# A change to a kernel

A Trainium2 kernel in raw Bass. Each change is traced through the code before it is run; then its result is given, and at the end why.

## The inputs

From the reference program:

~~~python
D_MODEL = 2048
BATCH = 1
SEQ = 256
DEPTH = 1
D_MIX = D_MODEL
C_CONV = D_MIX // 2
HEAD_DIM = 64
N_HEADS = (D_MIX - C_CONV) // HEAD_DIM
N_KV = 2
GROUP = N_HEADS // N_KV
ATTN_W = N_HEADS * HEAD_DIM
KV_W = N_KV * HEAD_DIM
CONV_WIDTH = 31
WINDOW = 128
BLOCK = 128
LN_EPS = 1e-5
NEG_INF = -1e30
DEEPNORM_ALPHA = (2 * DEPTH) ** 0.25
DEEPNORM_BETA = (8 * DEPTH) ** -0.25
SPLIT_SIZES = (C_CONV, C_CONV, C_CONV, ATTN_W, KV_W, KV_W, ATTN_W)
D_IN = sum(SPLIT_SIZES)
SPLIT_POINTS = tuple(int(p) for p in np.cumsum(SPLIT_SIZES)[:-1])
MEM_LEN = 256
EPS = 1e-6
NEG = -1e30
BIG = 1e30
NSA_HEADS = 8
NSA_KV_HEADS = 2
NSA_GROUP = NSA_HEADS // NSA_KV_HEADS
NSA_DK = 128
NSA_DV = 128
CMP_LEN = 32
CMP_STRIDE = 16
CMP_HIDDEN = 256
SEL_BLOCK = 64
SEL_TOP = 16
WINDOW_2 = 512
NSA_QBLOCK = 64
GLA_HEADS = 4
GLA_DK = 128
GLA_DV = 256
GLA_GATE_RANK = 16
GLA_GATE_NORM = 16.0
GLA_CHUNK = 64
D_MIX_2 = NSA_HEADS * NSA_DV + GLA_HEADS * GLA_DV
MEM_HEADS = 4
MEM_DH = 128
def setup_inputs(seed=0):
    out = dict(first_inputs(seed))
    for name, value in second_inputs(seed + 1).items():
        if name != "x":
            out[name + "_2"] = value
    return out
def setup_inputs(seed=0):
    import zlib
    import numpy as np
    out = dict(_drawn_inputs(seed))
    spreads = {}
    factors = {'b_in': 7.48,
     'conv_b': 6.968,
     'conv_ln_g': 2.712,
     'conv_ln_b': 8.0,
     'sinks': 8.0,
     'g_q_2': 2.92,
     'g_kc_2': 7.798,
     'g_ks_2': 5.559,
     'g_kw_2': 5.297,
     'b_gk_2': 3.714,
     'g_gla_out_2': 3.132,
     'g_cross_2': 8.0,
     'g_mem_2': 8.0,
     'g_cq_2': 8.0,
     'g_ck_2': 8.0,
     'g_ffn_2': 8.0}
    for name, (base, spread) in spreads.items():
        noise = np.random.default_rng([zlib.crc32(name.encode()), seed]).standard_normal(out[name].shape)
        drawn = base * np.exp(spread * noise) if base else spread * noise
        out[name] = jnp.asarray(drawn.astype(out[name].dtype))
    for name, factor in factors.items():
        out[name] = (out[name] * factor).astype(out[name].dtype)
    return out
~~~

## The kernel

This version passes the check below. Parts that the changes do not touch are left out, as marked.

~~~python
from contextlib import ExitStack
import concourse.bass as bass
from concourse import mybir
P = 128
ALU = mybir.AluOpType
ACT = mybir.ActivationFunctionType
F32 = mybir.dt.float32
F32R = mybir.dt.float32r
I32 = mybir.dt.int32
U8 = mybir.dt.uint8
AX_X = mybir.AxisListType.X
T = 256
# ... lines 13 to 15 left out
NG = 512
STEP = 2
CHUNK = 4
LEAD = 3
NSLOT = 4
NRAW = 4
# ... lines 22 to 43 left out
def stack_kernel(nc, a, out):
    w_in, w_out, w_in2, w_out2 = a["w_in"][0], a["w_out"][0], a["w_in_2"][0], a["w_out_2"][0]
    groups = []
    def group(name, w, col, n, kt=KT, k0=0, x0=0, opens=True, closes=True, tiles=None, starts=(True, True)):
        tiles = list(range(x0, x0 + kt)) if tiles is None else tiles
        starts = [opens and st for st in starts]
        groups.append(dict(name=name, w=w, col=col, n=n, kt=kt, k0=k0, x0=x0, opens=opens, closes=closes, tiles=tiles,
                           starts=starts, ns=kt // STEP))
    SEVEN = (0, 1, 2, 3, 4, 5, 6)
    TILES7 = tuple(range(8, 12))
    rest = [k for k in range(KT) if k not in TILES7]
    def seven_products(name, w, cols_):
        groups.append(dict(name=name, w=w, cols=cols_, n=NG, kt=0, opens=False, closes=False, ns=len(SEVEN) + 1))
    def output_groups(name, w):
        for j in range(2):
            group(f"{name}{j}first", w, NG * j, NG, kt=KT // 2, closes=False)
# ... lines 60 to 63 left out
    for j in range(2):
        group(f"cm{j}first", w_in, T * j, 512, kt=CHUNK, closes=False)
    for j in range(2):
        group(f"cm{j}", w_in, T * j, 512, kt=KT - CHUNK, k0=CHUNK, x0=CHUNK, opens=False)
    for name, col, n in (("q0", 3 * C, 512), ("q1", 3 * C + 512, 512), ("kv", 4 * C, 256),
# ... lines 69 to 71 left out
        group(name, w_in, col, n)
    output_groups("wo", w_out)
    group("mk", a["w_ck_2"][0], 0, NG)
    for name, col, n in (("ncmp", 1024, 512), ("nq0", 0, 512), ("nq1", 512, 512), ("nslc", 1536, 512),
# ... lines 76 to 78 left out
        group(name, w_in2, col, n)
# ... lines 80 to 85 left out
    PARTS = ((0, 6), (6, 5))
    for part, (g0, n) in enumerate(PARTS):
        for j in range(g0, g0 + n):
            if j >= 1:
                seven_products(f"fs{j}", a["w_gu_2"][0], (NG * j, FF + NG * j))
# ... lines 91 to 95 left out
        if part == 0:
            for j in range(4):
                group(f"fd{part}{j}", a["w_down_2"][0], NG * j, NG, kt=4 * n, k0=4 * g0)
        else:
            early, late = 4 * (n - 1), 4
            group("fd10first", a["w_down_2"][0], 0, NG, kt=early, k0=4 * g0, closes=False)
            group("fd11first", a["w_down_2"][0], NG, NG, kt=late, k0=4 * g0, closes=False)
            group("fd10", a["w_down_2"][0], 0, NG, kt=late, k0=4 * g0 + early, x0=early, opens=False)
            group("fd11", a["w_down_2"][0], NG, NG, kt=early, k0=4 * g0 + late, x0=late, opens=False)
            for j in (2, 3):
                group(f"fd{part}{j}", a["w_down_2"][0], NG * j, NG, kt=4 * n, k0=4 * g0)
    down = (("fd00", "fd01", "fd02", "fd03"), ("fd10first", "fd11first", "fd10", "fd11", "fd12", "fd13"))
    at_step = opened = 0
    G = {g["name"]: g for g in groups}
    for i, g in enumerate(groups):
        g["i"], g["s0"] = i, at_step
        at_step += g["ns"]
        if "cols" in g:
# ... lines 114 to 117 left out
        else:
            first_half = G[g["name"] + "first"]
# ... lines 120 to 125 left out
    for g in groups:
        if "cols" in g:
            g["c0"] = len(chunks)
            for col, done in zip(g["cols"], (6, 7)):
                src = g["w"].rearrange("(k p) n -> p k n", p=P)[:, TILES7[0]:TILES7[0] + CHUNK, col:col + NG]
                chunks.append(dict(src=src, n=NG, k=CHUNK, step=g["s0"], group=g, done=g["s0"] + done))
        for c in range(g["kt"] // CHUNK):
            k = g["k0"] + CHUNK * c
            if g["name"][:2] in ("fg", "fu"):
                k = g["tiles"][CHUNK * c]
            if g["w"] is w_out:
                k = (k + KT // 2) % KT
            src = g["w"].rearrange("(k p) n -> p k n", p=P)[:, k:k + CHUNK, g["col"]:g["col"] + g["n"]]
            chunks.append(dict(src=src, n=g["n"], k=CHUNK, step=g["s0"] + 2 * c, group=g, done=g["s0"] + 2 * c + 2))
            if g["name"].startswith("cm"):
                chunks[-1]["halves"] = [g["w"][:, h * C:(h + 1) * C].rearrange("(k p) n -> p k n", p=P)[
                    :, k:k + CHUNK, g["col"]:g["col"] + T] for h in range(2)]
            g.setdefault("c0", len(chunks) - 1)
            for i, (name, j) in enumerate(compress_after):
                if g["s0"] + STEP * c == G[name]["s0"] + j // STEP * STEP + 4:
                    chunks.append(dict(src=compress_src[i], n=256, k=8, step=None, group=None, direct=i))
    direct_chunks = [i for i, c in enumerate(chunks) if c["step"] is None]
    chunk_of_step, half_of_step, product_of, sums_before = {}, {}, {}, {}
    for i, c in enumerate(chunks):
        if c["step"] is not None and "cols" not in c["group"]:
            for h in range(2):
                chunk_of_step[c["step"] + h], half_of_step[c["step"] + h] = i, h
# ... lines 153 to 163 stand in the diff
    with ExitStack() as ctx:
        def sem(name):
            return ctx.enter_context(nc.semaphore(name))
        def place(name, kib, shape, dt=F32):
            return nc.alloc_sbuf_tensor_at(name, shape, dt, offset=int(kib * KIB))
# ... lines 169 to 173 left out
        raw = put("raw", 0, [P, NRAW, CHUNK * NG])
        hi = put("hi", 32, [P, NSLOT, STEP * NG], F32R)
        lo = put("lo", 48, [P, NSLOT, STEP * NG], F32R)
# ... lines 177 to 191 left out
        cols = const("cols", [P, 197])
# ... lines 193 to 207 left out
        ps_g = [[ctx.enter_context(nc.psum_tensor(f"ps_g{p}{t}", [P, NG], F32)) for t in range(TT)]
                for p in range(2)]
        ps_m = [ctx.enter_context(nc.psum_tensor(f"ps_m{i}", [P, NG], F32)) for i in range(4)]
        s_raw = [sem(f"raw_landed{i}") for i in range(NRAW)]
        s_first = [sem(f"first_k_tiles_landed{k}") for k in range(STEP)]
# ... lines 213 to 217 left out
        s_lo = sem("lo_ready")
# ... lines 219 to 236 left out
        def wait_raw(e, chunk, later=None):
            turns = 0 if later is None else plus(later, 16 * later[1] // (CHUNK // STEP * NRAW))
            in_halves = sum("halves" in ch for ch in chunks[chunk % NRAW:chunk + 1:NRAW])
            e.wait_ge(s_raw[chunk % NRAW], 16 * (chunk // NRAW + 1 + in_halves) + turns)
        def step_view(buf, s):
            n = step_cols[s]
# ... lines 243 to 250 stand in the diff
            return 2 if s + 1 in nulls else 1
        def pair_of(g):
            return g["pair"]
        def evacuated(e, g, later=None):
            e.wait_ge(s_free[pair_of(g)], TT * (g["turn"] + 1) + plus(later, TT))
        def psum_ready(e, g, later=None):
            e.wait_ge(s_used, g["s0"] + g["ns"] + plus_steps(later))
# ... lines 258 to 270 left out
        def build_pe(pe, name, src, before=None, only=None, later=None):
            u0, n = builds[name]
            turn = UNITS_GU if name.startswith("gu") else 4
            for u in (range(n) if only is None else only):
                if u0 + u >= turn:
                    pe.wait_ge(s_xl, u0 + u - turn + 1 + plus(later, UNITS_GU))
                    if before is not None:
                        before(u)
                elif before is not None:
                    before(u)
# ... lines 281 to 285 left out
        def build_act(act, name, dst, gain=None, before=None, only=None, later=None, offset=None):
            n = builds[name][1]
            for u in (range(n) if only is None else only):
                act.wait_ge(s_xt, by_pe[name] + u + 1 + plus(later, UNITS_GU))
                if before is not None:
                    before(u)
# ... lines 292 to 303 left out
        def build_dve(dve, name, dst_hi, dst_lo, gain=None, only=None, later=None):
            u0, n = builds[name]
            for u in (range(n) if only is None else only):
                dve.wait_ge(s_xh, u0 + u + 1 + plus(later, UNITS_GU))
                bank = build_bank(name, u)
                if gain is None:
                    dve.tensor_tensor(dst_lo(2 * u, 2).rearrange("p k t -> p (k t)"), bank[:],
                                      dst_hi(2 * u, 2).rearrange("p k t -> p (k t)").bitcast(F32),
                                      ALU.subtract).then_inc(s_xl, 1)
                else:
                    for k in range(2):
                        last = dve.scalar_tensor_tensor(
                            out=dst_lo(2 * u + k, 1).rearrange("p k t -> p (k t)"), in0=bank[:, k * T:(k + 1) * T],
                            scalar=gain(2 * u + k), in1=dst_hi(2 * u + k, 1).rearrange("p k t -> p (k t)").bitcast(F32),
                            op0=ALU.mult, op1=ALU.subtract)
# ... lines 319 to 329 left out
        def gemm(pe, g, j, opH, opL, before=None, later=None, used=1, each=None):
# ... lines 331 to 333 left out
            if before is not None:
                before(j)
            pe.wait_ge(s_hi, s + 1 + plus_steps(later))
            pe.wait_ge(s_lo, s + 1 + plus_steps(later))
            n = g["n"]
            for k in range(STEP):
                wh = step_view(hi, s)[:, k * n:(k + 1) * n]
                wl = step_view(lo, s)[:, k * n:(k + 1) * n]
                kk = STEP * j + k
# ... lines 343 to 346 left out
                for t in range(TT):
                    first = g["starts"][t] and here == 0
# ... lines 349 to 351 left out
                    pe.matmul(dst, xh, wh, start=first, stop=False)
# ... lines 353 to 356 left out
        def gemm_half(pe, g, j, opH, opL, t):
            s = g["s0"] + j
            pe.wait_ge(s_hi, s + 1)
            pe.wait_ge(s_lo, s + 1)
            n = g["n"]
            for k in range(STEP):
                wh = step_view(hi, s)[:, k * n:(k + 1) * n]
                wl = step_view(lo, s)[:, k * n:(k + 1) * n]
                kk = STEP * j + k
# ... lines 366 to 372 left out
        def gemm_T(pe, g, j, before=None):
# ... lines 374 to 376 left out
            if before is not None:
                before(j)
            n = g["n"]
            for k in range(STEP):
# ... lines 381 to 383 left out
                elif s > 0 and k == 0 or s == 0:
                    pe.wait_ge(s_hi, s + 1)
                    pe.wait_ge(s_lo, s + 1)
                kk = STEP * j + k
                first, final = g["opens"] and kk == 0, g["closes"] and kk == g["kt"] - 1
                kk += g["x0"]
                for ct in range(n // P):
# ... lines 391 to 393 left out
                    pe.matmul(dst, wh, aH[:, kk, :], start=first and ct % 2 == 0, stop=False)
# ... lines 395 to 397 left out
        def split_hi(act, s, later=None):
# ... lines 399 to 402 left out
                    act.wait_ge(s_first[k], 32)
                    act.copy(step_view(hi, s)[:, k * NG:(k + 1) * NG], raw_view(s)[:, k * NG:(k + 1) * NG]).then_inc(done, 1)
                return
            wait_raw(act, chunk_of_step[s], later)
            if s >= NSLOT:
# ... lines 408 to 413 stand in the diff
                return
            if s == 0:
                for k, made, done in ((0, s_first_hi, s_first_lo), (1, s_hi, s_lo)):
                    c = slice(k * NG, (k + 1) * NG)
                    dve.wait_ge(made, 1)
                    dve.tensor_tensor(step_view(lo, s)[:, c], raw_view(s)[:, c], step_view(hi, s)[:, c].bitcast(F32),
                                      ALU.subtract).then_inc(done, 1)
                return
            dve.wait_ge(s_hi, s + 1 + plus_steps(later))
            if s >= NSLOT:
                dve.wait_ge(s_used, s - NSLOT + 1 + plus_steps(later))
            dve.tensor_tensor(step_view(lo, s), raw_view(s), step_view(hi, s).bitcast(F32),
# ... lines 426 to 448 stand in the diff
            i = bias_groups.index(name)
            e.wait_ge(s_bias[i % 2], 16 * (i // 2 + 1))
            return bias[:, i % 2, :G[name]["n"]]
        q_sb = put("q_sb", 112, [P, TT, C])
        qT = put("qT", 120, [P, 8, T])
# ... lines 454 to 542 left out
        pT2 = [put(f"pT2_{i}", at, [P, 6, P]) for i, at in enumerate((200.75, 182.75))]
# ... lines 544 to 598 left out
        sg = put("sg", 160, [P, TT, NG])
        hn = put("hn", 164, [P, TT, NG])
# ... lines 601 to 607 left out
        fB = [put("fB0", 184, [P, TT, NG]), put("fB1", 197.75, [P, TT, NG])]
        fT = [put("fT0", 188, [P, 4, T]), put("fT1", 192, [P, 4, T])]
        tsH = put("tsH", 192, [P, 4, STEP, P], F32R)
        tsL = put("tsL", 196, [P, 4, STEP, P], F32R)
        ts = put("ts", 200, [P, 4, STEP, P])
# ... lines 613 to 618 stand in the diff
        s_q1 = sem("first_product_copied")
        s_q = sem("product_banks_evacuated")
        s_sg = sem("gates_through_silu")
        s_fb = sem("ffn_blocks_transposed")
        s_fw = [sem(f"ffn_blocks_stored{i}") for i in range(2)]
# ... lines 624 to 703 left out
        def _(sp):
            def load(c, src=None, later=None):
                ch = chunks[c]
                if c >= NRAW:
                    old = chunks[c - NRAW]
                    if old["step"] is None:
                        sp.wait_ge(s_direct, old["direct"] + 1)
                    else:
                        sp.wait_ge(s_lo, old["done"])
                dst = raw[:, c % NRAW, :ch["k"] * ch["n"]].rearrange("p (k n) -> p k n", k=ch["k"])
                if "halves" in ch:
                    for ks, landed in (((0, 1), s_first[0]), ((1, STEP), s_first[1]), ((STEP, CHUNK), s_raw[0])
                                       ) if c == 0 else (((0, CHUNK), s_raw[c % NRAW]),):
# ... lines 717 to 719 left out
                else:
                    sp.dma_start(dst, ch["src"] if src is None else src).then_inc(s_raw[c % NRAW], 16)
            for c, ch in enumerate(chunks[:G["fg0"]["c0"]]):
                g = ch["group"]
                if g is not None and g["name"] == "q0" and c == g["c0"]:
                    sp.dma_start(mem_rows[:], a["mem_2"][0].rearrange("(t p) d -> p t d", p=P)).then_inc(s_memr, 16)
                if g is not None and g["name"] == "nq1" and c == g["c0"]:
                    sp.wait_ge(bias_used, 4)
                    sp.dma_start(w_gk2[:], a["w_gk2_2"][0]).then_inc(s_p2, 16)
                    for i, w in enumerate(("w_ck2_2", "w_cv2_2")):
                        sp.dma_start(w_c2[:, i], a[w][0].rearrange("(k p) n -> p k n", p=P)).then_inc(s_p2, 16)
                if c in X_BEFORE:
                    q = X_BEFORE.index(c)
# ... lines 733 to 735 left out
                if g is not None and g["name"] in bias_groups and c == g["c0"]:
                    i = bias_groups.index(g["name"])
# ... lines 738 to 742 left out
                    sp.dma_start(bias[:, i % 2, :g["n"]], b[g["col"]:g["col"] + g["n"]].partition_broadcast(P)
                                 ).then_inc(s_bias[i % 2], 16)
                load(c)
                if g is not None and g["name"] in ("wo3", "mk") and c == g["c0"]:
                    i = ("wo3", "mk").index(g["name"])
# ... lines 748 to 750 left out
            for c in range(G["fg0"]["c0"], len(chunks)):
# ... lines 752 to 767 left out
        def _(pool):
# ... lines 769 to 785 left out
            def layer_two_constants():
# ... lines 787 to 799 left out
                own(pool.tensor_scalar(distc[:], distc[:], 15.5, 1.0, ALU.add, ALU.mult))
# ... lines 801 to 859 left out
                    for t in range(TT):
                        pool.dma_start(turned3[i, :, :, :, t, q, :].rearrange("b r k c -> r k b c"),
                                       fB[i][32 * q:32 * q + 32, t, :].rearrange("r (k b c) -> r k b c", k=4, b=4)
                                       ).then_inc(s_fw[i], 16)
            for i in range(2):
# ... lines 865 to 870 stand in the diff
                    for t in range(TT):
                        pool.dma_start(turned[:, :, :, t, q, :].rearrange("b r k c -> r k b c"),
                                       hb[32 * q:32 * q + 32, t, :].rearrange("r (k b c) -> r k b c", k=4, b=4)
                                       ).then_inc(s_hw, 16)
# ... lines 875 to 880 stand in the diff
        KT_AT = after_kv + 2
        pair_slot = {after_kv + 4 + 3 * u: u for u in range(HEADS // 2)}
        SM, EX, PT, PV, NM = 1, 2, 3, 5, 7
        GATE = [G["ag1"]["s0"] + 3, G["ga0"]["s0"] + 2]
        LN = G["ga1"]["s0"] + 3
# ... lines 886 to 894 left out
        def _(pe):
# ... lines 896 to 991 left out
            for g in groups[:13]:
                for j in range(g["ns"]):
# ... lines 994 to 1006 left out
                    if p - 1 in GATE:
                        h = GATE.index(p - 1)
# ... lines 1009 to 1025 left out
            def y_operand(first, second):
                return lambda k, n: first[:, k:k + n, :] if k < 8 else second[:, k - 8:k - 8 + n, :]
            for g in groups[13:19]:
# ... lines 1029 to 1048 left out
            def rows_T(srcs, ready):
                unit_begin(ready)
                for i, s in enumerate(srcs):
# ... lines 1052 to 1057 left out
            def direct(n):
# ... lines 1059 to 1065 left out
                for l in range(8):
                    q = 32 * (l % 4)
                    last = pe.matmul(ps_m[3 - i][q:q + 32, 0:T], kp[:, i, 8 * c + l],
                                     raw[:, chunk % NRAW, l * T:(l + 1) * T], start=(c == 0 and l < 4),
# ... lines 1070 to 1212 left out
            for g in groups[20:33]:
                for j in range(g["ns"]):
# ... lines 1215 to 1223 left out
                    if here in compress_after:
                        direct(compress_after.index(here))
# ... lines 1226 to 1281 left out
            def cross_T(buf, h, rows=None):
# ... lines 1283 to 1287 left out
                for i, (hh, t) in enumerate([(hh, t) for hh in (h, h + 1) for t in range(TT)]):
# ... lines 1289 to 1291 left out
            for g in groups[33:39]:
# ... lines 1293 to 1389 left out
            def product(i, j):
                g = G[f"fs{i}"]
                step = g["s0"] + j
                gate, up = [ps_g[pair_of(G[f"{side}{i}"])] for side in ("fg", "fu")]
# ... lines 1394 to 1404 left out
                if j == 2:
                    pe.wait_ge(s_tsl, 1)
                    if g["n7"] >= 1:
                        pe.wait_ge(s_q, g["n7"])
                if j == 6:
                    pe.wait_ge(s_free[pair_of(G[f"fu{i}"])], TT * G[f"fu{i}"]["turn"])
                pe.wait_ge(s_hi, step + 1)
                pe.wait_ge(s_lo, step + 1)
# ... lines 1413 to 1420 left out
                last.then_inc(s_used, steps_done(step))
# ... lines 1422 to 1430 left out
            for part, (g0, n) in enumerate(PARTS):
                for i in range(g0, g0 + n):
                    gate_up(i)
                for name in down[part]:
                    g = G[name]
                    for j in range(g["ns"] - (NSLOT if name == "fd13" else 0)):
                        gemm(pe, g, j, A(guH), A(guL),
                             (lambda j: pe.wait_ge(s_gul, g0 + (g["x0"] // STEP + j) // 2 + 1))
# ... lines 1439 to 1447 left out
        def _(act):
# ... lines 1449 to 1507 left out
            def col(c):
                return cols[:, c:c + 1]
            def squares(src, sums, scratch, count, ts=range(TT)):
                for t in ts:
                    act.activation(scratch, src[:, t, :], ACT.Square, accum_out=sums[:, t:t + 1]).then_inc(s_sqs, 1)
# ... lines 1513 to 1861 left out
            def gate_up(i, hidden=None):
# ... lines 1863 to 1866 left out
                for j in range(g["ns"]):
                    split_hi(act, g["s0"] + j + LEAD)
                    if i >= 1 and j == 2:
                        psum_ready(act, G[f"fs{i}"])
                        act.wait_ge(s_hb, i)
                        act.copy(sg[:, 0, :], ps_m[0][:]).then_inc(s_q1, 1)
# ... lines 1873 to 1880 left out
                for j in range(u["ns"]):
# ... lines 1882 to 1888 left out
                    if i == 0 and j == 3:
                        act.wait_ge(s_ts, 1)
# ... lines 1891 to 1900 left out
            for part, (g0, n) in enumerate(PARTS):
                for i in range(g0, g0 + n):
                    gate_up(i, i - 1 if i > g0 else None)
                first = G[down[part][0]]["s0"]
# ... lines 1905 to 1909 left out
        def _(dve):
            def link(ins):
                n_dve[0] += 1
                ins.then_inc(s_dve, 1)
                dve.wait_ge(s_dve, n_dve[0])
# ... lines 1915 to 1924 left out
            dve.tensor_copy(cols[:], ps_m[2][:, 0:197]).then_inc(s_colsb, 1)
# ... lines 1926 to 1941 left out
            def evac_gate(j):
# ... lines 1943 to 1945 left out
                for t in range(TT):
                    dve.tensor_tensor(stg[:, t, :], ps_g[pair_of(g)][t][:], b, ALU.add).then_inc(s_free[pair_of(g)], 1)
# ... lines 1948 to 1959 left out
            def conv(n):
                for j, k, c in conv_order[conv_at[0]:conv_at[0] + n]:
# ... lines 1962 to 1969 left out
                    if k == 0:
                        dve.tensor_scalar(cT[:, ct, :], src, w, cols[:, CB + ct:CB + ct + 1], ALU.mult,
                                          ALU.add).then_inc(s_conv, 1)
                    else:
                        dve.wait_ge(s_conv, i - 1)
                        dve.scalar_tensor_tensor(out=cT[:, ct, :], in0=src, scalar=w, in1=cT[:, ct, :],
                                                 op0=ALU.mult, op1=ALU.add).then_inc(s_conv, 1)
# ... lines 1977 to 2008 left out
            def center(h):
                dve.wait_ge(s_lns, 2)
                four = cT[:, 4 * h:4 * h + 4, :]
                dve.tensor_tensor(four, four, ps_m[0][:, 0:T].unsqueeze(1).to_broadcast([P, 4, T]),
                                  ALU.subtract).then_inc(s_lnd, 1)
            def conv_rstd():
                dve.wait_ge(s_lns, 4)
                dve.tensor_scalar(rstd_sb[:], ps_m[2][:, 0:T], LN_EPS, None, ALU.add).then_inc(s_lnv, 1)
# ... lines 2017 to 2026 left out
            def conv_lo(q):
                dve.wait_ge(s_ych, q + 1)
                dve.tensor_tensor(aL[:, 8 + 2 * q:10 + 2 * q, :], cT[:, 2 * q:2 * q + 2, :],
                                  aH[:, 8 + 2 * q:10 + 2 * q, :].bitcast(F32), ALU.subtract).then_inc(s_ycl, 1)
# ... lines 2031 to 2151 left out
            def variance(ap, n, eps=EPS):
                dve.tensor_scalar(ap, ap, 1.0 / n, eps, ALU.mult, ALU.add).then_inc(s_var, 1)
            first = G["mk"]["s0"]
# ... lines 2155 to 2157 left out
            def layer_norm_rows(c0, c1):
                for t in range(TT):
                    last = dve.scalar_tensor_tensor(out=x[:, t, c0:c1], in0=x[:, t, c0:c1], scalar=mean_ln[:, t:t + 1],
                                                    in1=ln_rows[:, 0, c0:c1], op0=ALU.subtract, op1=ALU.mult)
                link(last)
                for t in range(TT):
                    last = dve.scalar_tensor_tensor(out=x[:, t, c0:c1], in0=x[:, t, c0:c1], scalar=var_ln[:, t:t + 1],
                                                    in1=ln_rows[:, 1, c0:c1], op0=ALU.mult, op1=ALU.add)
                last.then_inc(s_xn, 1)
            def h_lo(us):
                build_dve(dve, "h", A(aH), A(aL), lambda k: cols[:, GM + k:GM + k + 1], only=us)
            layer_norm_rows(0, T)
            keep_up(first + 1)
            layer_norm_rows(T, NG)
            keep_up(first + 2)
            layer_norm_rows(NG, 2 * NG)
            keep_up(first + 3)
            h_lo([0, 1])
            keep_up(first + 5)
            layer_norm_rows(2 * NG, 3 * NG)
            keep_up(first + 6)
            h_lo([2, 3])
            keep_up(first + 8)
            layer_norm_rows(3 * NG, D)
            keep_up(first + 9)
            h_lo([4, 5])
            keep_up(first + 11)
            h_lo([6, 7])
            keep_up(G["ncmp"]["s0"] + 6)
            link(dve.tensor_scalar(colq, cols[:, GQ:GQ + 1], float(DK) ** -0.5, None, ALU.mult))
            dve.wait_ge(s_act, 4)
            link(dve.tensor_tensor(ss, ss_parts[:, 0], ss_parts[:, 1], ALU.add))
# ... lines 2190 to 2200 left out
            def head_squares(rows, scratch, sums):
                link(dve.tensor_tensor(scratch, rows, rows, ALU.mult))
                link(dve.tensor_reduce(sums, scratch, AX_X, ALU.add))
            def q_rows(i):
                evac_rows(f"nq{i}", lambda t: nq[:, t, 4 * i:4 * i + 4, :].rearrange("p h d -> p (h d)"))
                rows = nq[:, :, 4 * i:4 * i + 4, :]
                sums = ss_q[:, i].rearrange("p (t h) -> p t h", t=TT)
                p = G[f"nq{i}"]["s0"] + 8
                keep_up(p + 1)
                head_squares(rows, stg2[:].rearrange("p t (h d) -> p t h d", h=4), sums)
# ... lines 2211 to 2213 left out
                dve.tensor_tensor(rows, rows, sums.unsqueeze(3).to_broadcast([P, TT, 4, DK]),
                                  ALU.mult).then_inc(s_t2s, 1)
            def kv_rows(i, name, v_):
# ... lines 2217 to 2223 left out
                sums = ss_k[:, i].rearrange("p (t h) -> p t h", t=TT)
                head_squares(rows, stg2[:, :, T:2 * T].rearrange("p t (h d) -> p t h d", h=KVH), sums)
# ... lines 2226 to 2228 left out
                dve.tensor_tensor(rows, rows, sums.unsqueeze(3).to_broadcast([P, TT, KVH, DK]),
# ... lines 2230 to 2236 left out
            dve.tensor_reduce(fold[:], ident[:].rearrange("p (a b) -> p b a", b=32), AX_X, ALU.add)
# ... lines 2238 to 2240 left out
            for i, (src, pe0) in enumerate(((kcT, PEK), (vcT, PEV))):
                dve.wait_ge(s_t2c, i + 1)
                for h in range(2):
                    for kv in range(KVH):
                        last = dve.tensor_tensor(
                            kp[:, i, 16 * h:16 * h + 16, kv * NCMP:(kv + 1) * NCMP],
                            src[:, kv, 16 * h:16 * h + 16 * NCMP].rearrange("p (n b) -> p b n", b=16),
                            cols[:, pe0 + 16 * h:pe0 + 16 * h + 16].unsqueeze(2).to_broadcast([P, 16, NCMP]), ALU.add)
# ... lines 2249 to 2257 left out
            link(dve.tensor_reduce(ss_c, sq_c[:], AX_X, ALU.add))
# ... lines 2259 to 2269 left out
            for h in range(QH):
                last = dve.scalar_tensor_tensor(out=pc[:, :, h, 0:NCMP], in0=distc[:, :, 0:NCMP],
                                                scalar=2.0 ** -(h + 1), in1=src[:, :, h, 0:NCMP], op0=ALU.mult,
                                                op1=ALU.add)
# ... lines 2274 to 2277 left out
            dve.tensor_tensor(pcv, pcv, mxc.unsqueeze(2).to_broadcast([P, TT * QH, NCMP]), ALU.subtract).then_inc(s_csm, 1)
            keep_up(G["nwin"]["s0"] + 6)
            dve.wait_ge(s_cexp, 1)
            link(dve.tensor_reduce(denc, pcv, AX_X, ALU.add))
# ... lines 2282 to 2295 left out
            def softmax2(u):
# ... lines 2297 to 2300 left out
                link(dve.scalar_tensor_tensor(out=sS2[:, u % 2, :], in0=dist2[:], scalar=2.0 ** -(h + 1),
                                              in1=ps_m[2][:, 0:3 * P], op0=ALU.mult, op1=ALU.add))
# ... lines 2303 to 2314 left out
            def normalize2(u):
# ... lines 2316 to 2321 left out
                for t in range(TT):
                    last = dve.scalar_tensor_tensor(out=yn[:, t, h, :], in0=ps_m[1 + 2 * (u % 2)][:, t * DK:(t + 1) * DK],
                                                    scalar=rden2[:, u, t:t + 1], in1=yn[:, t, h, :], op0=ALU.mult,
                                                    op1=ALU.add)
# ... lines 2326 to 2333 left out
            for t in range(TT):
                dve.scalar_tensor_tensor(out=gates[:, t, :], in0=ps_g[pair_of(g)][t][:, 0:24], scalar=r2[:, t:t + 1],
                                         in1=bgate[:], op0=ALU.mult, op1=ALU.add)
# ... lines 2337 to 2351 left out
            for i in range(4, 31):
# ... lines 2353 to 2356 left out
                if i == 28:
                    dve.wait_ge(s_z, 3)
                    link(dve.scalar_tensor_tensor(out=gz[:], in0=gz[:], scalar=0.0, in1=QK[1][:], op0=ALU.min, op1=ALU.subtract))
                if i in (29, 30):
                    for h in (2 * i - 58, 2 * i - 57):
                        last = dve.tensor_tensor_scan(gb[:, h, :], ones[:], gz[:, h * T:(h + 1) * T], 0.0, ALU.mult, ALU.add)
# ... lines 2363 to 2384 left out
            def level_diff(i):
# ... lines 2386 to 2389 left out
                dve.tensor_tensor(e_[:, :, 0, :], ref, b_[:, :, 0, :], ALU.subtract)
                dve.tensor_tensor(e_[:, :, 1, :], b_[:, :, 1, :], ref, ALU.subtract).then_inc(s_gE, 1)
# ... lines 2392 to 2446 left out
            def y2_lo(us):
                build_dve(dve, "y2", y2_hi_at, y2_lo_at,
                          lambda k: cols[:, GNS:GNS + 1] if k < 8 else cols[:, GGL + k % 2:GGL + k % 2 + 1], only=us)
# ... lines 2450 to 2476 left out
            def residual(name, later=None):
# ... lines 2478 to 2480 left out
                for t in range(TT):
                    c = x[:, t, bass.ds(j * NG + plus(later, 2 * NG), NG)]
                    dve.tensor_tensor(c, c, ps_g[pair_of(g)][t][:], ALU.add).then_inc(s_free[pair_of(g)], 1)
            def hq_lo(u):
                build_dve(dve, "hq", A(aH), A(aL), lambda k: cols[:, GC + k:GC + k + 1], only=[u])
# ... lines 2486 to 2527 left out
            link(dve.tensor_scalar(colcq, cols[:, GCQ:GCQ + 1], float(DK) ** -0.5, None, ALU.mult))
# ... lines 2529 to 2561 left out
            def oc_lo(u):
                dve.wait_ge(s_och, u + 1)
                dve.tensor_tensor(ocL[:, u, :], head_bank(u)[:, T:], ocH[:, u, :].bitcast(F32), ALU.subtract
# ... lines 2565 to 2574 left out
            def hf_lo(us):
                build_dve(dve, "hf", A(aH), A(aL), lambda k: cols[:, GF + k:GF + k + 1], only=us)
            def turned_lo(i):
                dve.wait_ge(s_fh, i + 1)
                for k in range(8 + 4 * i, 12 + 4 * i):
                    last = dve.scalar_tensor_tensor(out=aL[:, k, :], in0=fT[i][:, k - 8 - 4 * i, :],
                                                    scalar=cols[:, GF + k:GF + k + 1], in1=aH[:, k, :].bitcast(F32),
                                                    op0=ALU.mult, op1=ALU.subtract)
# ... lines 2583 to 2599 left out
                dve.reciprocal(ss_x3, ss_x3).then_inc(s_ffs, 1)
                dve.wait_ge(s_ffs, 1)
            def token_sums():
                for k in range(CHUNK):
                    last = dve.tensor_scalar(fT[0][:, k, :], fT[0][:, k, :], cols[:, GF + 8 + k:GF + 9 + k], None, ALU.mult)
# ... lines 2605 to 2614 stand in the diff
                                  tsH[:].rearrange("p s k t -> p (s k t)").bitcast(F32), ALU.subtract).then_inc(s_tsl, 1)
            def product_banks(i):
# ... lines 2617 to 2624 stand in the diff
                for t in range(TT):
                    dve.tensor_tensor(sg[:, t, :], sg[:, t, :], ps_g[pair_of(g)][t][:], ALU.add).then_inc(s_free[pair_of(g)], 1)
            def ups(i):
                g = G[f"fu{i}"]
                psum_ready(dve, g)
                if i == 0:
                    evacuated(dve, G["fg0"])
                for t in range(TT):
                    if i == 0:
                        last = dve.scalar_tensor_tensor(out=hn[:, t, :], in0=ps_g[pair_of(g)][t][:], scalar=ss_x3[:, t:t + 1],
                                                        in1=sg[:, t, :], op0=ALU.mult, op1=ALU.mult)
                    else:
                        last = dve.tensor_tensor(hn[:, t, :], hn[:, t, :], ps_g[pair_of(g)][t][:], ALU.add)
                    last.then_inc(s_free[pair_of(g)], 1)
            def hidden_rows(i):
                evacuated(dve, G[f"fu{i}"])
                if i >= 1:
                    dve.wait_ge(s_sg, G[f"fs{i}"]["n7"] + 1)
                    for t in range(TT):
                        last = dve.scalar_tensor_tensor(out=hn[:, t, :], in0=hn[:, t, :], scalar=ss_x3[:, t:t + 1],
                                                        in1=sg[:, t, :], op0=ALU.mult, op1=ALU.mult)
                    link(last)
            def hidden_squares():
                for t in range(TT):
                    last = dve.transpose(hb[:, t, :], hn[:, t, :])
                last.then_inc(s_hb, 1)
            def gate_up(i, hidden=None):
                g, u = G[f"fg{i}"], G[f"fu{i}"]
                if i >= 1:
                    for j in range(G[f"fs{i}"]["ns"]):
                        keep_up(G[f"fs{i}"]["s0"] + j)
# ... lines 2656 to 2671 left out
                for j in range(u["ns"]):
# ... lines 2673 to 2677 left out
                    if i == 0 and j == 4:
                        token_sums_lo()
                    if j == 4 and hidden is not None:
                        hidden_lo(hidden, A(guH, 4 * (hidden - g0)), A(guL, 4 * (hidden - g0)))
                    if i + 1 < g0 + n:
# ... lines 2683 to 2690 stand in the diff
                    last = dve.tensor_tensor(dst(2 * h, 2).rearrange("p k t -> p (k t)"),
                                             hnT[:, 2 * h:2 * h + 2, :].rearrange("p k t -> p (k t)"),
                                             src_hi(2 * h, 2).rearrange("p k t -> p (k t)").bitcast(F32), ALU.subtract)
                last.then_inc(s_gul, 1)
            for part, (g0, n) in enumerate(PARTS):
                for i in range(g0, g0 + n):
                    gate_up(i, i - 1 if i > g0 else None)
                first = G[down[part][0]]["s0"]
                ups(g0 + n - 1)
                hidden_rows(g0 + n - 1)
                hidden_squares()
                keep_up(first + 6)
                hidden_lo(g0 + n - 1, A(guH, 4 * (n - 1)), A(guL, 4 * (n - 1)))
                for i in range(4):
                    g = G[f"fd{part}{i}"]
                    end = g["s0"] + g["ns"]
                    if g["name"] == "fd03":
                        for p in range(end - 5, end - 1):
                            keep_up(p)
                            sums_for(PARTS[1][0], p)
                    keep_up(end - 1)
                    if g["name"] == "fd03":
                        sums_for(PARTS[1][0], end - 1)
                    if g["name"] != "fd13":
                        residual(f"fd{part}{i}")
            for t in range(TT):
# ... lines 2717 to 2720 left out
                for h in range(2):
                    c = slice(3 * NG + h * T, 3 * NG + (h + 1) * T)
                    dve.tensor_tensor(x[:, t, c], x[:, t, c], ps_g[pair_of(g)][t][:, h * T:(h + 1) * T], ALU.add
# ... lines 2724 to 2744 left out
~~~

## The check

Each version is built for the chip and then run in the instruction-level simulator with its race detector on. The run must end, and the outputs must be finite and agree with the reference within bounds. A version can fail by a data race, a semaphore race, a deadlock, NaN or inf, wrong values, a read of memory that it has not written, or a refusal by the build. The simulator fills memory that was never written with NaN and refuses most reads of bytes that still belong to an earlier tile.

## Change 1, to the kernel above

~~~diff
--- before.py
+++ after.py
@@ -153,11 +153,11 @@
     nulls = []
     for n, g in enumerate([g for g in groups if "cols" in g]):
         g["n7"] = n
-        for j, (col, half, sums) in enumerate(((0, 0, 0), (0, 1, 0), (0, 0, 1), (1, 0, 2), (0, 0, 3), (0, 1, 4), (1, 1, 0))):
+        for j, (col, half, sums) in enumerate(((0, 0, 0), (0, 1, 0), (1, 0, 0), (1, 0, 0), (1, 0, 1), (0, 1, 2), (1, 1, 0))):
             step = g["s0"] + j
             chunk_of_step[step], half_of_step[step], product_of[step] = g["c0"] + col, half, (g, j)
             if sums:
-                sums_before[step] = 4 * n + sums
+                sums_before[step] = 2 * n + sums
         nulls.append(g["s0"] + len(SEVEN))
     n_steps = at_step
     step_cols = [g["n"] for g in groups for _ in range(g["ns"])]
@@ -243,8 +243,8 @@
             return buf[:, s % NSLOT, :STEP * n]
         def raw_view(s):
             c, n = chunk_of_step[s], step_cols[s]
-            if s in product_of and product_of[s][1] in (2, 4):
-                return (ws1 if product_of[s][1] == 2 else ws2)[:]
+            if s in product_of and product_of[s][1] in (3, 4):
+                return (ws1 if product_of[s][1] == 3 else ws2)[:]
             half = half_of_step[s] * STEP * n
             return raw[:, c % NRAW, half:half + STEP * n]
         def steps_done(s):
@@ -408,6 +408,10 @@
                 act.wait_ge(s_used, s - NSLOT + 1 + plus_steps(later))
             if s in sums_before:
                 act.wait_ge(s_sums, sums_before[s])
+            if s in product_of and product_of[s][1] == 2:
+                act.wait_ge(s_t1, 16 * (product_of[s][0]["n7"] + 1))
+            if s in product_of and product_of[s][1] == 3:
+                act.wait_ge(s_t3, 32 * (product_of[s][0]["n7"] + 1))
             act.copy(step_view(hi, s), raw_view(s)).then_inc(s_hi, steps_done(s))
         def split_lo(dve, s, later=None):
             if s >= n_steps or s in nulls:
@@ -426,23 +430,18 @@
                               ALU.subtract).then_inc(s_lo, steps_done(s))
         def weight_sum(dve, i, t):
             g = G[f"fs{i}"]
-            b, n = g["s0"], 4 * g["n7"]
-            b11, b21, b12, b22 = [raw[:, (g["c0"] + col) % NRAW, h * STEP * NG:(h + 1) * STEP * NG]
-                                  for col in range(2) for h in range(2)]
+            b, n = g["s0"], 2 * g["n7"]
+            b11, b21, t1, b22 = [raw[:, (g["c0"] + col) % NRAW, h * STEP * NG:(h + 1) * STEP * NG]
+                                 for col in range(2) for h in range(2)]
             if t == 0:
-                wait_raw(dve, g["c0"])
                 wait_raw(dve, g["c0"] + 1)
-                dve.tensor_tensor(ws1[:], b12, b11, ALU.subtract).then_inc(s_sums, 1)
+                dve.wait_ge(s_t1, 16 * (g["n7"] + 1))
+                dve.wait_ge(s_tsl, 1)
+                dve.tensor_tensor(ws2[:], b22, t1, ALU.add).then_inc(s_sums, 1)
             if t == 1:
-                dve.tensor_tensor(b12, b22, b12, ALU.subtract).then_inc(s_sums, 1)
-            if t == 2:
+                dve.wait_ge(s_lo, b + 2)
                 dve.wait_ge(s_sums, n + 1)
-                dve.wait_ge(s_tsl, 1)
-                dve.tensor_tensor(ws2[:], b22, ws1[:], ALU.subtract).then_inc(s_sums, 1)
-            if t == 3:
-                dve.wait_ge(s_lo, b + 2)
-                dve.wait_ge(s_sums, n + 3)
-                dve.tensor_tensor(b21, b21, ws2[:], ALU.subtract).then_inc(s_sums, 1)
+                dve.tensor_tensor(b21, b21, ws2[:], ALU.add).then_inc(s_sums, 1)
         bias_groups = ["kv", "ag0", "ag1", "wo0", "wo1", "wo2", "wo3"]
         bias_used = sem("output_bias_added")
         def bias_slot(e, name):
@@ -613,6 +612,8 @@
         ws1 = put("ws1", small_at["bias"], [P, STEP * NG])
         ws2 = put("ws2", 200, [P, STEP * NG])
         s_sums = sem("weight_sums_made")
+        s_t1 = sem("first_weight_sum_landed")
+        s_t3 = sem("third_weight_sum_landed")
         s_ts = sem("token_sums_made")
         s_tsh = sem("token_sums_hi")
         s_tsl = sem("token_sums_lo")
@@ -865,6 +866,24 @@
                 pool.wait_ge(s_fw[i], 16 * 4 * TT)
                 pool.dma_start(fT[i][:].rearrange("p k t -> p (k t)"),
                                turned3[i].rearrange("b r k t a c -> (b r) (k t a c)")).then_inc(s_fr[i], 16)
+            def landed_sums(g):
+                n, c = g["n7"], g["c0"] + 1
+                gate, up = [g["w"].rearrange("(k p) n -> p k n", p=P)[:, TILES7[0]:TILES7[0] + CHUNK, col:col + NG]
+                            for col in g["cols"]]
+                third = ws1[:].rearrange("p (k n) -> p k n", k=STEP)
+                first = raw[:, c % NRAW, 0:STEP * NG].rearrange("p (k n) -> p k n", k=STEP)
+                if n == 0:
+                    pool.wait_ge(s_ts, 1)
+                else:
+                    pool.wait_ge(s_lo, sevens[n - 1]["s0"] + 4)
+                pool.dma_start(third, up[:, 0:STEP]).then_inc(s_t3, 16)
+                pool.wait_ge(s_t3, 32 * n + 16)
+                pool.dma_start(third, up[:, STEP:CHUNK], accum_op=ALU.add).then_inc(s_t3, 16)
+                wait_raw(pool, c)
+                pool.dma_start(first, gate[:, 0:STEP], accum_op=ALU.add).then_inc(s_t1, 16)
+            sevens = [g for g in groups if "cols" in g]
+            ends = [g0 + n - 1 for g0, n in PARTS]
+            landed_sums(G["fs1"])
             for i in range(FF // NG):
                 pool.wait_ge(s_hb, i + 1)
                 for q in range(4):
@@ -875,6 +894,11 @@
                 pool.wait_ge(s_hw, 16 * 4 * TT * (i + 1))
                 pool.dma_start(hnT[:].rearrange("p k t -> p (k t)"), turned.rearrange("b r k t a c -> (b r) (k t a c)")
                                ).then_inc(s_hr, 16)
+                if i in ends[:1]:
+                    landed_sums(G[f"fs{i + 1}"])
+                    landed_sums(G[f"fs{i + 2}"])
+                if i + 1 not in ends and i not in ends:
+                    landed_sums(G[f"fs{i + 2}"])
         WINDOW_CONSTS = 7
         POOL_CONSTS = 19
         after_kv = G["kv"]["s0"] + 8
@@ -2605,10 +2629,10 @@
                 link(last)
                 x11, x12, x21, x22 = [fT[0][:, STEP * h:STEP * (h + 1), t * P:(t + 1) * P] for t in range(TT)
                                       for h in range(2)]
-                link(dve.tensor_tensor(ts[:, 0], x21, x22, ALU.add))
+                link(dve.tensor_tensor(ts[:, 0], x21, x22, ALU.subtract))
                 dve.tensor_tensor(ts[:, 2], x11, x21, ALU.subtract)
                 link(dve.tensor_tensor(ts[:, 1], ts[:, 0], x11, ALU.subtract))
-                dve.tensor_tensor(ts[:, 3], x12, ts[:, 1], ALU.subtract).then_inc(s_ts, 1)
+                dve.tensor_tensor(ts[:, 3], x12, ts[:, 1], ALU.add).then_inc(s_ts, 1)
             def token_sums_lo():
                 dve.wait_ge(s_tsh, 1)
                 dve.tensor_tensor(tsL[:].rearrange("p s k t -> p (s k t)"), ts[:].rearrange("p s k t -> p (s k t)"),
@@ -2617,8 +2641,8 @@
                 dve.wait_ge(s_q1, G[f"fs{i}"]["n7"] + 1)
                 link(dve.tensor_tensor(hn[:, 0, :], sg[:, 0, :], ps_m[2][:], ALU.add))
                 link(dve.tensor_tensor(sg[:, 1, :], hn[:, 0, :], ps_m[3][:], ALU.add))
-                dve.tensor_tensor(hn[:, 0, :], hn[:, 0, :], ps_m[1][:], ALU.add)
-                dve.tensor_tensor(hn[:, 1, :], sg[:, 1, :], ps_m[1][:], ALU.add).then_inc(s_q, 1)
+                dve.tensor_tensor(hn[:, 0, :], ps_m[1][:], hn[:, 0, :], ALU.subtract)
+                dve.tensor_tensor(hn[:, 1, :], ps_m[1][:], sg[:, 1, :], ALU.subtract).then_inc(s_q, 1)
             def gate_rows(i):
                 g = G[f"fg{i}"]
                 psum_ready(dve, g)
@@ -2683,8 +2707,8 @@
                         sums_for(i + 1, u["s0"] + j)
             def sums_for(i, p):
                 before = G[f"fs{i}"]["s0"] - p
-                if before in (5, 4, 3, 1):
-                    weight_sum(dve, i, (5, 4, 3, 1).index(before))
+                if before in (2, 1):
+                    weight_sum(dve, i, (2, 1).index(before))
             def hidden_lo(i, src_hi, dst, later=None):
                 dve.wait_ge(s_guh, i + 1 + plus(later, 1))
                 for h in range(2):
~~~

### Trace

1. Hunks in order.
 - The step table gives step 2 = (1,0), step 3 = (1,0) and step 4 = (1,0) with sum 1. Step 5 is (0,1) with sum 2, and `sums_before` becomes `2 * n + sums`.
 - `raw_view` takes `ws1` at product 3 and `ws2` at product 4.
 - `split_hi` gains waits on `s_t1` and `s_t3`.
 - `weight_sum` shrinks to two DVE sums.
 - Two semaphores are new.
 - Pool gains `landed_sums`, with two DMAs into `ws1` and one accumulating DMA into `raw`.
 - Signs change in `ts`, in `product_banks` and in the trigger of `sums_for`.

2. Is the algebra still right? Let b11, b21 be the gate halves, b12, b22 the up halves, and x11, x12, x21, x22 the token operands.
 - New weights: T1 = b12+b11, T3 = b12+b22, T2 = b22+T1, T4 = b21+T2.
 - New tokens: S1 = x21-x22, S2 = S1-x11, S3 = x11-x21, S4 = x12+S2.
 - This is the old scheme with x12, x22, b12 and b21 negated, and with T1 and S4 stored negated.
 - The old scheme had `hn0 = m0+m2`, `sg1 = hn0+m3`, and up rows = those plus m1. So m0 = x11·b11, m2 = S2·T2, m3 = S3·T3, m1 = S1·T1.
 - The negated input gives C12 and C22 with flipped sign, and m1 is also flipped. So C12 = m1-(m0+m2)+S4·b22 and C22 = m1-(m0+m2+m3) plus its bank.

3. Expand C12 as a test. m1 = (x21-x22)(b11+b12). m0+m2 = x11b11+(x21-x22-x11)(b22+b12+b11). Their difference is x11b12-(x21-x22-x11)b22. S4·b22 = (x12+x21-x22-x11)b22. The sum is x11b12+x12b22, as wanted.

4. Expand C22 and C21.
 - m1-(m0+m2+m3) = x11b12-(x21-x22-x11)b22-(x11-x21)(b12+b22) = x21b12+x22b22. That is right with nothing further from the seven.
 - C21 = m0+m2+m3+x22·T4. m0+m2+m3 equals m1-(x21b12+x22b22) = x21b11-x22b11-x22b12-x22b22. Adding x22(b21+b22+b12+b11) leaves x21b11+x22b21. Right.
 - C11 does not touch changed data: P1 uses b11 at step 0. P2 uses b21 at step 1, before its overwrite.
 - The operand lines inside `product` are left out. Steps 2, 3 and 4 keep the old order T1, T3, T2, so the token pairing needs no edit.

5. In-place hazards in `product_banks`: `sg[:, 1]` is linked and reads the old `hn[:, 0]` before the overwrite. Each new subtract has one PSUM and one SBUF input, within the rule the Trainium skill gives in its PSUM page of at most one PSUM tensor input for VectorE.

6. T1 in raw: who orders the accumulating DMA?
 - Pool does `wait_raw(pool, c)` on the full count for `c = c0+1`, then `pool.dma_start(first, gate[:, 0:STEP], accum_op=ALU.add)`.
 - The source is gate k 0:2 = b11 and the destination holds b12. Both are [128, 2, 512] fp32.
 - ACT waits for `16 * (n7 + 1)` on `s_t1` before step 2, and DVE's low split follows `s_hi`. DVE's T2 also waits on `s_t1`.
 - T3 does not read this raw half, since it fetches b12 and b22 from HBM. So turning b12 into T1 hurts no reader.
 - The slot is reloaded only after `s_lo >= s0+7`, well past `s_t1`.

7. T3 in `ws1`: the plain DMA signals 16, Pool waits `32 * n + 16`, the accumulating DMA brings `s_t3` to 32(n+1), and ACT step 3 waits for exactly that. The DMA page of the Trainium skill requires an accumulate to wait for the earlier DMA's full semaphore count; that wait is present. n=0: 16, 32. n=4: 144, 160. n=9: 304, 320.

8. Overwrite of `ws1` for n>=1: Pool waits `s_lo >= sevens[n-1].s0+4`, the increment of step 3's low split. That split waited for `s_hi` of step 3, so both readers are finished. It also means the ACT wait on the old `s_t3` value passed, so increments of two rounds never mix. For `s_t1`, consecutive sevens are 8 chunks apart on 4 slots, so the second landing follows the first seven's `s_lo`.

9. First `ws1` write: Pool waits `s_ts`, signalled by DVE near fu0's start, long after the bias additions. The former first write was at fu0 step 3. Other tenants of those bytes are in lines left out, and the printed lines show none.

10. `ws2`: T2 is written at before = 2 (p = b-2) after `s_tsl`, so `ts` at 200 KiB has been read. For fs1 that is fu0 j=6, after `token_sums_lo` at j=4. ACT step 4 waits 2n+1. Of the previous round's readers, ACT's step 4 and the T4 sum are closed by the `s_hi` waits of the low splits of steps 4 and 5, and the low split of step 4 itself by DVE's later `s_used` waits, since PE waits for `s_lo` before it multiplies.

11. b21: at before = 1 DVE waits `s_lo >= b+2`, so b21 has been split both ways, and `s_sums >= n+1` with n = 2·n7 covers T2. ACT step 5 waits 2·n7+2. The dropped `wait_raw(dve, g["c0"])` is covered, because step 1 was split from that chunk. b22 keeps `wait_raw(c0+1)`. `keep_up(b-1)` reaches step b+2 at LEAD 3, so neither sum is behind its reader.

12. Does Pool's order deadlock?
 - Calls: fs1 before the loop; after i=0..3, fs2..fs5; i=4 none; i=5 gives fs6 and fs7; i=6,7,8 give fs8..fs10; i=9,10 none. All ten come once, in n order.
 - fs1: chunk c0+1 needs the chunk four earlier, fu0's second, done at fu0.s0+4, which needs nothing further from Pool.
 - fs3, issued after i=1: needs `s_lo` of fs2.s0+4 and fu2.s0+2. fs2's sums were landed after i=0. `hidden_lo(1)` inside fu2 at j=4 needs i=1's DMA, already issued. Closed.

13. The part boundary: after i=5 (`s_hb` 6, signalled before the down groups), fs6 waits for a chunk whose slot frees at fd03.s0+8. DVE stops for `s_t1` only at p = end-2, later than that. Then fs7 needs fs6.s0+4 and fu6.s0+2. Part two's first `gate_up` has hidden None, so no unissued i=6 transpose is needed. `sums_for` for fs6 is called at end-5..end-1, covering before 2 and 1.

14. Engine legality: accumulation is issued from Pool, where the Trainium skill's DMA page places it. Sources are DRAM, destinations SBUF fp32, with dim 0 the partitions and no repeated destination elements. `sevens` is bound before the first call, and the names `s_t1`, `s_t3` exist before the engine bodies run.

15. Weighing: signs, counts, reuse and Pool's order all close. The riskiest access is the accumulating DMA on raw's b12 half, closed by `wait_raw(pool, c)` before it and `act.wait_ge(s_t1, ...)` after it. What remains is the unseen tenancy of the bias bytes and the omitted product lines. The forecast is a pass.

Verdict before the run: it passes the check (chance of passing: 84 in 100).

### Result

The version passed the check. It also gave the right result on a Trainium2 chip.

## Why change 1 passed

A near version deadlocked:

~~~text
DeadlockException: Deadlock detected!
simulate(): machine quiescent with 6 timeline(s) still parked — deadlock:
  Core 0: PL waits for DVE, DVE waits for PL.
  Core 0: PL is stuck at I-1136 (DMACopy, kernel.py:891): hidden_blocks_transposed (Sem160) is 6 and must be >= 7. DVE I-16806 (StreamTranspose, kernel.py:2672) would add 1, but comes 30 instructions after I-16762, where DVE is stuck; 4 more instructions would add to it.
[cut]
~~~

From that version to this one:

~~~diff
--- before.py
+++ after.py
@@ -897,4 +897,5 @@
                 if i in ends[:1]:
                     landed_sums(G[f"fs{i + 1}"])
+                    landed_sums(G[f"fs{i + 2}"])
                 if i + 1 not in ends and i not in ends:
                     landed_sums(G[f"fs{i + 2}"])
~~~

The place most easily broken is Pool's single program order. Pool makes the landings of each `fs` group and also serves each hidden block after `pool.wait_ge(s_hb, i + 1)`. `fs7` has n7 = 6, so DVE's `dve.wait_ge(s_t1, 16 * (g["n7"] + 1))` needs 112, at two steps before `fs7`. The transpose that raises `s_hb` to 7 belongs to block 6 and comes later in DVE's order. The landing for `fs7` must therefore be issued before Pool waits for 7. The second call under `if i in ends[:1]:`, `landed_sums(G[f"fs{i + 2}"])` with i = 5, does this.

The near version lacks that call. Neither condition gives `fs7` elsewhere, so `s_t1` stops at 96. Its message shows Pool waiting for `hidden_blocks_transposed` to go from 6 to 7, and DVE stuck 30 instructions before the `StreamTranspose` that would add 1. DVE's own semaphore is cut; it is likely `s_t1`.

In this version the early landing closes no new cycle: it waits for `fs6` step 3's low split and for a raw slot freed in `fu6`, neither of which needs block 6 served. The deciding rule is from the code: an in-order queue must not wait for something that depends on its own later instruction.

The trace in hindsight. The forecast was right. Steps 12 and 13 decided it: "i=5 gives fs6 and fs7", and the part boundary needs "no unissued i=6 transpose". Step 15 nevertheless ranked the accumulate on raw as the riskiest access.

Step 8 is false where it says "consecutive sevens are 8 chunks apart on 4 slots". From `fs5` to `fs6` the four down groups add 4 × 6 = 24 chunks, so that gap is 32 if the usual gap is 8. The reuse conclusion stands. Step 2 is incomplete where it says "with T1 and S4 stored negated": with b21 negated the old b21 - T2 becomes -(b21 + T2), so the new T4 is stored negated as well. Steps 3 and 4 expand the products directly and do not depend on that list. Step 1 is loose where it puts the trigger of `sums_for` among the sign changes: that hunk changes the step offsets from (5, 4, 3, 1) to (2, 1).

Steps 4, 6, 8, 9, 12 and 13 lean partly on left-out lines: product operands, gate and up chunk counts, where `s_ts` is signalled, and tenants of the bias bytes. The pass settles the algebra, the tenancy doubt and the absence of a deadlock in the simulator; the chip's right result was reported separately.

To carry over. When one in-order queue both feeds a consumer and waits for that consumer's progress, list its calls at every loop boundary. Check that each landing is issued before the queue's first wait that can be met only after that landing is used.
